# A change to a kernel

A Trainium2 kernel in raw Bass. Each change is traced through the code before it is run; then its result is given, and at the end why.

## The inputs

From the reference program:

~~~python
D_MODEL = 1024
BATCH = 1
SEQ = 512
DEPTH = 1
DN_HEADS = 4
DN_HEAD_DIM = 128
DN_WIDTH = DN_HEADS * DN_HEAD_DIM
CONV_WIDTH = 4
CHUNK = 64
SWA_HEADS = 8
SWA_KV_HEADS = 2
SWA_GROUP = SWA_HEADS // SWA_KV_HEADS
SWA_HEAD_DIM = 64
SWA_WIDTH = SWA_HEADS * SWA_HEAD_DIM
SWA_KV_WIDTH = SWA_KV_HEADS * SWA_HEAD_DIM
WINDOW = 128
MIX_WIDTH = DN_WIDTH + SWA_WIDTH
IN_SIZES = (3 * DN_WIDTH, DN_WIDTH, DN_HEADS, DN_HEADS, SWA_WIDTH, SWA_KV_WIDTH, SWA_KV_WIDTH)
IN_COLS = sum(IN_SIZES)
N_EXPERTS = 32
TOP_K = 4
D_FF = D_MODEL
SWIGLU_ALPHA = 1.702
SWIGLU_LIMIT = 7.0
MOE_BLOCK = 128
EPS = 1e-6
NEG = -1e30
DEPTH_2 = 2
GRID_W = 64
CTX_LEN = 256
Q_BLOCK = 128
ROPE_BASE = 10000.0
NEG_INF = -1e30
MLA_HEADS = 8
MLA_NOPE = 64
MLA_ROPE = 32
MLA_V = 64
MLA_Q_RANK = 256
MLA_KV_RANK = 256
GQA_HEADS = 8
GQA_KV_HEADS = 2
GQA_DIM = 64
WIN_HEADS = 8
WIN_KV_HEADS = 2
WIN_DIM = 64
CONV_CH = 512
CONV_K = 3
AB_MIX = MLA_HEADS * MLA_V + GQA_HEADS * GQA_DIM
AB_IN = sum(AB_SPLIT)
def setup_inputs(seed=0):
    out = dict(first_inputs(seed))
    for name, value in second_inputs(seed + 1).items():
        if name != "x":
            out[name + "_2"] = value
    return out
def setup_inputs(seed=0):
    import zlib
    import numpy as np
    out = dict(_drawn_inputs(seed))
    spreads = {}
    factors = {'norm1_w': 3.921,
     'dn_norm_w': 4.838,
     'q_norm_w': 8.0,
     'k_norm_w': 8.0,
     'sinks': 120.196,
     'b_router': 3.209,
     'b_up': 23.116,
     'b_down': 28.417,
     'mla_cq_gain_2': 8.0,
     'mla_ckv_gain_2': 3.037,
     'mla_q_gain_2': 8.0,
     'mla_k_gain_2': 8.0,
     'gqa_q_gain_2': 8.0,
     'gqa_k_gain_2': 8.0,
     'win_q_gain_2': 8.0,
     'win_k_gain_2': 8.0,
     'win_sink_2': 8.0,
     'norm2_w': 3.029}
    for name, (base, spread) in spreads.items():
        noise = np.random.default_rng([zlib.crc32(name.encode()), seed]).standard_normal(out[name].shape)
        drawn = base * np.exp(spread * noise) if base else spread * noise
        out[name] = jnp.asarray(drawn.astype(out[name].dtype))
    for name, factor in factors.items():
        out[name] = (out[name] * factor).astype(out[name].dtype)
    return out
~~~

## The kernel

This version passes the check below. Parts that the changes do not touch are left out, as marked.

~~~python
import numpy as np
import concourse.bass as bass
from concourse import mybir
from concourse.alu_op_type import AluOpType as ALU
from contextlib import ExitStack
F32 = mybir.dt.float32
I32 = mybir.dt.int32
U32 = mybir.dt.uint32
BF16 = mybir.dt.bfloat16
ACT = mybir.ActivationFunctionType
AX = mybir.AxisListType
EPS = 1e-6
# ... lines 13 to 22 left out
NSLOT_X = NSLOT + 3
# ... lines 24 to 32 left out
    def at(self, n):
        return self.sem, self.base + n
    def here(self):
        self.base = self.n
def constants():
# ... lines 38 to 71 left out
    return {n: np.ascontiguousarray(a, np.float32) for n, a in
            dict(cst0=c0, cst1=c1, cst1b=swa, cst2=c2, cst3=c3).items()}
# ... lines 74 to 76 left out
def emit(nc, D, out, ctx):
    def sem(name):
        return ctx.enter_context(nc.semaphore(name))
# ... lines 80 to 86 left out
    PP = [ctx.enter_context(nc.psum_tensor(f"ps{i}", [128, 1024], F32)) for i in range(4)]
    PS = [PP[b // 2][:, (b % 2) * 512:(b % 2) * 512 + 512] for b in range(8)]
# ... lines 89 to 103 left out
    cst0 = alloc(256)
    ident, ones = cst0[:, 0:128], cst0[:, 128:256]
# ... lines 106 to 121 left out
    MOD = dram("mod_rows", (6144,))
# ... lines 123 to 131 left out
    done, bank, read = {}, {}, {}
# ... lines 133 to 138 left out
            signals[name] = count(name)
        return signals[name]
    def next_stage():
        for c in [pe, dve, act, pool, *signals.values()]:
            c.here()
    def meet(also=(), but=None):
        for e, f in zip(engines, finished):
            if e is not but:
                e.drain().then_inc(*f.up())
        for e in engines:
            for f in finished:
                e.wait_ge(*f.now())
            for t in also:
                e.wait_ge(*t)
    def fill(e, b, key=None):
        if fills[b]:
            e.wait_ge(free[b].sem, fills[b])
        fills[b] += 1
        if key is not None:
            read[key] = free[b], fills[b]
            bank[key] = PS[b]
        return PS[b]
    turn = [0]
    order = list(range(8))
    def next_bank(e, key):
        turn[0] = (turn[0] + 1) % len(order)
        return fill(e, order[turn[0]], key)
    def emptied(key):
        c, n = read[key]
        return c.sem, n
    def empties(key):
        return read[key][0].up()
# ... lines 171 to 176 stand in the diff
            k = i.shape[0]
            r = e.transpose(o, i, ident[0:k, 0:k])
        return r
    loads = []
    def cols(n0, n):
        return lambda v: v.rearrange("p (k n) -> p k n", n=512)[:, :, n0:n0 + n]
    def kp(w):
        return w.rearrange("(k p) n -> p k n", p=128)
    def pk(w):
        return w.rearrange("(p k) n -> p k n", k=8)
    def x512(w):
        return w.rearrange("p (k n) -> p k n", n=512)
    class Block:
        def __init__(self, col, *parts, half=None):
            self.col, self.parts = col, parts
            self.half, self.again = half, half == 1
    def plan():
        whole = iter([0, *range(NTWICE + 1, NWHOLE)])
        twice = iter(range(1, NTWICE + 1))
        joined = iter(range(NJOIN, NMIX))
        halves = iter(range(NMOST, NJOIN, 2))
        mixed = iter(zip(range(NWHOLE, NMOST), range(NMIX, NEXP)))
        for kind in PLAN:
            if kind == "S":
                p = next(whole)
                yield Block(p + NTWICE if p else 0, (0, 128, p))
            if kind == "E":
                p, p2 = next(twice), next(joined)
                yield Block(2 * p - 1, (0, 128, p), half=0)
                yield Block(2 * p, (0, 64, p), (64, 64, p2), half=1)
            if kind == "P":
                p = next(halves)
# ... lines 209 to 219 left out
    joint = {p for i, b in enumerate(blocks) if b.half == 0 for _, _, _, p in both(i)}
# ... lines 221 to 262 left out
    for what, i in expert_steps():
        h = blocks[i].half
        if what == "up" and h is not None:
            for q in range(2 * h, 2 * h + 2):
                for place in dict.fromkeys(p for _, _, _, p in both(i)):
# ... lines 268 to 270 left out
        for q in (range(4) if what == "up" else range(4, 6)):
            for _, _, place in blocks[i].parts:
# ... lines 273 to 308 left out
        at = wide_at + (s - NSLOT) * 4096 if s < NSLOT_X - 1 else wide_at - 4096
        return mem[:, at:at + 4096] if s >= NSLOT else ring[:, s * 4096:(s + 1) * 4096]
    used, landed, before, taken, issued = {}, {}, {}, [0], [0]
    sums = [0] * NSLOT_X
    held = {}
    for n, parts in enumerate(loads):
        before[n] = held.get(slot_of(n), -1)
        held[slot_of(n)] = n
        sums[slot_of(n)] += 16 * len(parts)
        landed[n] = loaded[slot_of(n)].sem, sums[slot_of(n)]
# ... lines 319 to 352 left out
    dcv, dcb, dcc, dx, dc, d1 = [dma_count(n) for n in ("cvec", "b_ada", "cst0", "x", "const", "cst1")]
# ... lines 354 to 371 left out
    def pe_modulation(e):
# ... lines 373 to 384 left out
        for j in range(4):
            i = e.matmul(columns[:, :, j], modrow[:, j * 128:j * 128 + 128], ident[:, 0:128:32], start=True, stop=True)
# ... lines 387 to 396 left out
    def dve_modulation(e):
# ... lines 398 to 405 left out
        e.tensor_copy(modF, PS[7][:, 0:16]).then_inc(*empties("mod_columns"))
        e.wait_ge(*done["rows"])
        e.tensor_copy(VF[:, 0:n_rows], PS[4][:, 0:n_rows]).then_inc(*empties("rows"))
# ... lines 409 to 422 left out
        for k in range(1, 8, 2):
            e.wait_ge(*done["h1", k])
            e.tensor_scalar(H1[:, k, :], PS[k], A1[:, k:k + 1], modF[:, k:k + 1], ALU.mult, ALU.add).then_inc(*empties(("h1", k)))
    def act_modulation(e):
# ... lines 427 to 452 left out
        for k in range(0, 8, 2):
            e.wait_ge(*done["h1", k])
            e.activation(H1[:, k, :], PS[k], ACT.Identity, bias=modF[:, k:k + 1], scale=A1[:, k:k + 1]).then_inc(*empties(("h1", k)))
    def sp_modulation(e):
# ... lines 457 to 462 left out
        e.dma_start(cst0, D["cst0"]).then_inc(*dcc.up(16))
        for _ in range(3):
# ... lines 465 to 506 left out
    groups = [(0, [row_parts(0, 0, 4, D["b_ada"][0, 2048 * g:2048 * g + 2048], MOD[2048 * g:2048 * g + 2048])]) for g in range(1, 3)]
    for places in ([(0, 4, 0, 0)], [(0, 2, 0, 2048), (2, 4, 1, 0)], [(0, 4, 1, 1024)]):
        groups.append((1, [row_parts(r, j0, j1, D["mod_b_2"][l, c0:c0 + 512 * (j1 - j0)], MOD2[l][r, c0:c0 + 512 * (j1 - j0)])
                           for j0, j1, l, c0 in places for r in range(2)]))
    rows_stored = lambda n: 16 * sum(len(groups[q][1]) for q in range(n % 2, n + 1, 2))
    biases_in = lambda n: 16 * sum(len(groups[q][1]) for q in range(n + 1))
    def load_mod_biases(e, n):
        for rows, bias, dst in groups[n][1]:
# ... lines 515 to 522 left out
    def pe_mixer(e):
        sw_squared, probs = signal("sw_squared"), signal("sw_probs")
        def delta():
            for n in range(16):
# ... lines 527 to 530 left out
                o = next_bank(e, ("dn", n))
# ... lines 532 to 535 left out
                if 1 <= n <= 8:
                    o = next_bank(e, ("l2", n - 1))
# ... lines 538 to 541 left out
        def sw_sum(i):
            o = next_bank(e, ("sw_sum", i))
# ... lines 544 to 546 left out
        def scores(h):
            p0, kv = 64 * (h % 2), h // 4
            for n in range(4):
                lo = max(n - 1, 0) * 128
                N = (n + 1) * 128 - lo
                o = next_bank(e, ("sw_s", h, n))
# ... lines 553 to 555 left out
        def turn_probs(h):
            e.wait_ge(*probs.at(h + 1))
            for n in range(4):
                o = next_bank(e, ("sw_t", h, n))
# ... lines 560 to 562 left out
        def values(h):
            p0, kv = 64 * (h % 2), h // 4
            o = next_bank(e, ("sw_v", h))
# ... lines 566 to 576 left out
        for i in range(4):
            o = next_bank(e, ("sw_x", i))
# ... lines 579 to 586 left out
        for i in range(4, 6):
            o = next_bank(e, ("sw_x", i))
# ... lines 589 to 592 left out
        for i in range(4):
            o = next_bank(e, ("abv", i))
# ... lines 595 to 599 left out
        filler = delta()
        next(filler)
        next(filler)
        o = next_bank(e, "cums")
# ... lines 604 to 609 left out
        for h in range(8):
            if h < 7:
                scores(h + 1)
            next(filler, None)
            turn_probs(h)
            next(filler, None)
            values(h)
        for _ in filler:
            pass
    def dve_mixer(e):
# ... lines 620 to 728 left out
        filler = delta()
        next(filler)
        next(filler)
# ... lines 732 to 737 left out
        for h in range(8):
# ... lines 739 to 741 left out
            next(filler, None)
            next(filler, None)
            e.wait_ge(*done["sw_v", h])
            e.tensor_copy(MIX[p0:p0 + 64, 4 + h // 2, :], bank["sw_v", h][p0:p0 + 64, :]).then_inc(*empties(("sw_v", h)))
        for _ in filler:
            pass
    def act_mixer(e):
# ... lines 749 to 806 left out
        filler = delta()
        next(filler)
        next(filler)
# ... lines 810 to 813 left out
        for h in range(8):
            if h < 7:
                scores(h + 1)
            next(filler, None)
# ... lines 818 to 825 left out
            next(filler, None)
        for _ in filler:
# ... lines 828 to 859 left out
    def mod_steps():
        for n in range(len(groups)):
# ... lines 862 to 864 left out
    def pe_mods(e):
        e.wait_ge(*done["cvec"])
        for n, q, k in mod_steps():
# ... lines 868 to 873 left out
            for j in range(4):
                i = e.matmul(o[32 * j:32 * j + 32, :], cvec[:, groups[n][0], 2 * q + k, :], w[:, k, j * 512:j * 512 + 512],
# ... lines 876 to 889 left out
    def pool_mods(e):
        for n, q, k in mod_steps():
            if q == 3 and k:
                e.wait_ge(*emptied(("om", n)))
                for rows, bias, dst in groups[n][1]:
                    e.dma_start(dst, mrow[rows, n % 2, :]).then_inc(*dms[n % 2].up(16))
                if n + 1 < len(groups):
                    load_mod_biases(e, n + 1)
            yield
    def steps(filler, n=1):
        for _ in range(n):
            next(filler, None)
# ... lines 902 to 923 left out
        def at(place):
            p = places.index(place)
            if scan and (p < 7 or p % 4):
                steps(scan)
            steps(mods, at_places.get(place, 0))
# ... lines 929 to 933 left out
    def pe_chunks(e, hp, at):
        at("begin")
        for n, h, i in units_of(hp):
            gm = GM[:, n % 4, :]
            o = next_bank(e, ("gd", hp, n))
# ... lines 939 to 946 left out
        def turn_l(n):
            o = next_bank(e, ("lt", hp, n))
# ... lines 949 to 951 left out
        for n, h, i in units_of(hp):
            kT, qT = QKV[:, 4 + h, tok(i)], QKV[:, h, tok(i)]
            o = next_bank(e, ("vk", hp, n))
            transposes(e, [(o[:, 0:128], QKV[:, 8 + h, tok(i)]), (o[:, 128:256], kT)]).then_inc(*pe.up())
            done["vk", hp, n] = pe.now()
            o = next_bank(e, ("kk", hp, n))
# ... lines 958 to 966 left out
        for lv in range(1, 6):
            for n in range(8):
                o = next_bank(e, ("x1", hp, lv, n))
# ... lines 970 to 978 left out
            for n in range(8):
                o = next_bank(e, ("x2", hp, lv, n))
# ... lines 981 to 989 left out
        for n, h, i in units_of(hp):
            e.wait_ge(*emptied(("x2", hp, 5, n)))
            o = next_bank(e, ("u", hp, n))
            e.matmul(o[:, 0:128], XX[:, n, 128:256], uv(h, i), start=True, stop=True).then_inc(*pe.up())
            done["u", hp, n] = pe.now()
            o = next_bank(e, ("w", hp, n))
# ... lines 996 to 1003 left out
    def dve_chunks(e, hp, at):
        units = units_of(hp)
# ... lines 1006 to 1010 left out
        if hp == 0:
            for u in units[0:4]:
                dve_decays(e, hp, *u)
        at("g3")
        for u in units[4:8]:
# ... lines 1016 to 1018 left out
        for n, h, i in units:
# ... lines 1020 to 1028 left out
            if n % 4 == 3:
# ... lines 1030 to 1033 left out
                e.tensor_tensor(xl, ident.unsqueeze(1).to_broadcast([128, 4, 128]), xl, ALU.subtract).then_inc(*signal("x_left").up())
            if n % 2:
                at(f"k{n}")
        for lv in range(1, 6):
# ... lines 1038 to 1042 left out
            if lv < 5:
                for n, h, i in units[2 * lv - 2:2 * lv]:
# ... lines 1045 to 1056 left out
        for n, h, i in units:
# ... lines 1058 to 1095 left out
    def pool_chunks(e, hp, at):
# ... lines 1097 to 1106 left out
        for n in range(8):
# ... lines 1108 to 1110 left out
            e.tensor_tensor(XX[:, n, 128:256], ident, XX[:, n, 128:256], ALU.subtract).then_inc(*signal("x_right").up())
# ... lines 1112 to 1122 left out
    def pe_scan(e, hp):
        vn_made, state = signal("vn_made"), signal("state")
        ws = lambda a: PS[a][:, 0:128]
        ko = lambda a: PS[a][:, 128:256]
# ... lines 1127 to 1151 left out
        o = next_bank(e, ("o_sum", hp))
# ... lines 1153 to 1162 left out
        for a in range(2):
            o = next_bank(e, ("o_scale", hp, a))
            for k in range(4):
                m = e.matmul(o[:, tok(k)], orn[:, hp, 4 * a + k:4 * a + k + 1].to_broadcast([128, 128]), ident, start=True, stop=True)
# ... lines 1167 to 1169 left out
    def dve_scan(e, hp):
        ws = lambda a: PS[a][:, 0:128]
        ko = lambda a: PS[a][:, 128:256]
# ... lines 1173 to 1276 left out
    nothing = iter(())
# ... lines 1278 to 1340 left out
    def pe_project(e, src, tcs, tag, between=None, begun=None):
        for c in range(2):
# ... lines 1343 to 1348 left out
            for i in tcs:
                if c == 0 and begun:
                    o, ks = bank[tag, c, i], (2, 3)
                else:
                    o, ks = next_bank(e, (tag, c, i)), range(8)
# ... lines 1354 to 1372 left out
    def pe_out1(e):
        def turn_h2(i):
            for g in range(2):
                o = next_bank(e, ("h2t", i, g))
# ... lines 1377 to 1379 left out
        def logits(i):
            o = next_bank(e, ("logit", i))
# ... lines 1382 to 1396 left out
        for l in range(2):
            o = next_bank(e, ("later", l))
# ... lines 1399 to 1401 left out
        o = next_bank(e, "ranks")
# ... lines 1403 to 1406 left out
        o = next_bank(e, "rows")
# ... lines 1408 to 1587 left out
    class Lane:
        def __init__(self, tag):
            (self.x_turned, self.x_copied, self.up, self.glu, self.lin, self.linear, self.gate, self.acted, self.a_turned,
             self.a_copied, self.down, self.y_copied) = [sem(f"{n}_{tag}") for n in (
# ... lines 1592 to 1594 left out
    def pe_turn_x(e, L, i, hh):
# ... lines 1596 to 1598 left out
        transposes(e, [(PS[4][:, q * 128:q * 128 + 128], XG[:, i % 2, (hh * 4 + q) * 128:(hh * 4 + q + 1) * 128])
# ... lines 1600 to 1602 left out
    def pe_up(e, L, i, parts, between):
# ... lines 1604 to 1609 left out
        for n in range(4):
            for c0, rows, x in [(c, r, x) for c0, rows, x, tile in parts for c, r in tiles(c0, rows)]:
                bias_product(e, PS[n], x, n, 0, c0, rows)
        for q in range(4):
# ... lines 1614 to 1619 left out
            for kk in range(2):
                k = 2 * q + kk
                for n in range(4):
                    for c0, rows, wt in wts:
                        m = e.matmul(PS[n][c0:c0 + rows, :], XGT[:, u, k * 128 + c0:k * 128 + c0 + rows], wt[:, kk, n * 512:n * 512 + 512],
# ... lines 1625 to 1627 left out
    def pe_up_half(e, L, i, h, parts, between):
# ... lines 1629 to 1633 left out
        for b, c0, rows, x, tile in parts:
            for g in range(2):
                bias_product(e, PS[2 * g + b], x, 2 * g + h, 0, c0, rows)
        for kh in range(2):
# ... lines 1638 to 1643 left out
            for kk in range(4):
                k = 4 * kh + kk
                for g, whole in ((0, True), (1, True), (0, False), (1, False)):
                    for b, c0, rows, wt in wts:
                        if whole == (b == 0):
                            m = e.matmul(PS[2 * g + b][c0:c0 + rows, :], XGT[:, (a + b) % 2, k * 128 + c0:k * 128 + c0 + rows],
# ... lines 1650 to 1653 left out
    def pe_turn_a(e, L, i, hh):
# ... lines 1655 to 1657 left out
        transposes(e, [(PS[5][:, q * 128:q * 128 + 128], ACTV[:, (hh * 4 + q) * 128:(hh * 4 + q + 1) * 128])
# ... lines 1659 to 1665 left out
    def pe_down(e, L, i, parts, half=None, between=lambda q: None):
        at, copied = acts_of(L, i, half)
        if i:
            e.wait_ge(L.y_copied, 2 * i)
        for n in range(2):
            for c0, rows, x in [(c, r, x) for c0, rows, x, tile in parts for c, r in tiles(c0, rows)]:
                bias_product(e, PS[6 + n], x, n, 1, c0, rows)
        for q in range(2):
# ... lines 1674 to 1679 left out
            for kk in range(4):
                k = 4 * q + kk
                for n in range(2):
                    for c0, rows, wt in wts:
                        m = e.matmul(PS[6 + n][c0:c0 + rows, :], at[:, k * 128 + c0:k * 128 + c0 + rows], wt[:, kk, n * 512:n * 512 + 512],
# ... lines 1685 to 1687 left out
    def dve_copy_x(e, L, i, hh, ups=None):
# ... lines 1689 to 1692 left out
        e.tensor_copy(XGT[:, i % 2, hh * 512:hh * 512 + 512], PS[4]).then_inc(L.x_copied, 1)
    def dve_swiglu(e, L, i):
# ... lines 1695 to 1697 left out
        for n in range(2):
            c = slice(n * 512, n * 512 + 512)
            e.tensor_scalar(T1[:, c], PS[n], 7.0, None, ALU.min).then_inc(L.glu, 1)
        for n in range(2):
            c = slice(n * 512, n * 512 + 512)
            e.tensor_scalar(T2[:, c], PS[2 + n], 7.0, -7.0, ALU.min, ALU.max).then_inc(L.lin, 1)
# ... lines 1704 to 1710 left out
    def dve_copy_a(e, L, i, hh):
# ... lines 1712 to 1714 left out
        e.tensor_copy(ACTT[:, hh * 512:hh * 512 + 512], PS[5]).then_inc(L.a_copied, 1)
    def dve_copy_a_half(e, L, i, h, b):
# ... lines 1717 to 1722 left out
        at = Y[:, (a + 1) % 2, :] if b else ACTT
        e.tensor_copy(at[:, h * 512:h * 512 + 512], PS[5]).then_inc(L.a_copied, 1)
# ... lines 1725 to 1731 left out
    def act_copy_y(e, L, i):
# ... lines 1733 to 1735 left out
        for n in range(2):
            e.activation(Y[:, i % 2, n * 512:n * 512 + 512], PS[6 + n], ACT.Copy).then_inc(L.y_copied, 1)
# ... lines 1738 to 1751 left out
    sequence = list(dict.fromkeys(p for b in blocks for _, _, p in b.parts))
    last_block = {p: i for i, b in enumerate(blocks) for _, _, p in b.parts}
# ... lines 1754 to 1774 left out
    def pe_experts(e):
# ... lines 1776 to 1792 left out
        for what, i in expert_steps():
            h, ps = blocks[i].half, [p for _, _, p in blocks[i].parts]
# ... lines 1795 to 1812 left out
            elif what == "up":
                pe_up_half(e, main, i, h, both_parts(i), beside_up)
                for kh in range(2):
                    give_back({p for _, _, _, p in both(i)}, 2 * h + kh, (main.up, 4 * i + 2 * kh + 2))
# ... lines 1817 to 1977 left out
    with nc.Block() as block:
        @block.tensor
        def _(e):
            pe_extras(e)
        @block.vector
        def _(e):
            dve_extras(e)
        @block.scalar
        def _(e):
            act_extras(e)
        @block.gpsimd
        def _(e):
            pool_extras(e)
        @block.sync
        def _(e):
# ... lines 1993 to 2013 left out
    R = lambda at, *dims: spare[:, at:at + int(np.prod(dims))].rearrange("p (a n) -> p a n", n=dims[1])
# ... lines 2015 to 2034 left out
    def pe_adaln_turn(e, l, i, xn, ready):
        e.wait_ge(*ready)
        for g in range(2):
            o = next_bank(e, ("ht", l, i, g))
# ... lines 2039 to 2093 left out
    def whole(filler):
        for _ in filler:
            pass
    def pe_pairs_t(e, tag, src, H, tcs):
        for h in range(H // 2):
            for g in range(0, len(tcs), 4):
                part = tcs[g:g + 4]
                o = next_bank(e, (tag, h, g))
# ... lines 2102 to 2109 left out
    def pe_twice_t(e, tag, src, H, tcs):
        for h in range(H):
            for g in range(0, len(tcs), 4):
                part = tcs[g:g + 4]
                o = next_bank(e, (tag, h, g))
# ... lines 2115 to 2123 left out
    def rows_product(e, HT, w, n0, n, i, key):
        o = next_bank(e, key)
        products(e, o[:, 0:n], [(HT[:, k, tok(i)], w[:, k, n0:n0 + n]) for k in range(8)]).then_inc(*pe.up())
        done[key] = pe.now()
    def features_product(e, HT, w, n0, lo, n, key):
        o = next_bank(e, key)
# ... lines 2130 to 2135 left out
    def pe_layer1(e):
# ... lines 2137 to 2145 left out
        m2, w2 = take()
        w1, w2 = x512(w1), x512(w2)
        e.wait_ge(*landed[m1])
        e.wait_ge(*landed[m2])
        for i in (4, 5):
            projections(i)
        pe_adaln_turn(e, 0, 0, eights(XN[:, 0, :]), signal("rows_normed").at(1))
        for i in range(4):
            if i < 3:
                pe_adaln_turn(e, 0, i + 1, eights(XN[:, (i + 1) % 2, :]), signal("rows_normed").at(i + 2))
            projections(i)
        used[m1] = used[m2] = pe.now()
        m, w = take()
        w = x512(w)
        e.wait_ge(*landed[m])
        for i in range(4):
            for lo, n in span:
                features_product(e, HT, w, i * 128, lo, n, ("cq", i, lo))
        used[m] = pe.now()
        for a in range(2):
            e.wait_ge(*signal("cq_squared").at(2 * (a + 1)))
            for lo, n in span:
                o = next_bank(e, ("cq_sum", a, lo))
                products(e, o[:, 0:n], [(ones, cq_sq[:, i, lo:lo + n]) for i in range(2)]).then_inc(*pe.up())
                done["cq_sum", a, lo] = pe.now()
        for c in range(2):
            m, w = take()
            w = x512(w)
            e.wait_ge(*landed[m])
            for i in range(4):
                for lo, n in span:
                    features_product(e, HT, w, i * 128, lo, n, ("gate", c * 4 + i, lo))
            used[m] = pe.now()
# ... lines 2179 to 2184 stand in the diff
            for k in range(4):
                u = i % 2 * 4 + k
                e.wait_ge(*dyg[u].at(16 * (i // 2 + 1)))
                if k == 0:
                    e.tensor_scalar(acc, YG[:, u, :], GT[:, i, 0:1], None, ALU.mult).then_inc(*dve.up())
                else:
                    e.wait_ge(*dve.now())
                    e.scalar_tensor_tensor(acc, YG[:, u, :], GT[:, i, k:k + 1], acc, ALU.mult, ALU.add).then_inc(*dve.up())
                done["yg", i, k] = dve.now()
            e.wait_ge(*dve.now())
            if i == 0:
                e.wait_ge(*dgr.at(16))
            e.tensor_tensor(acc, acc, GR, ALU.mult).then_inc(*dve.up())
            e.wait_ge(*dve.now())
            e.tensor_tensor(X[:, i, :], X[:, i, :], acc, ALU.add).then_inc(*dve.up())
            done["combined", i] = dve.now()
        def sums(i):
            e.wait_ge(*emptied(("gq", i)))
            e.wait_ge(*emptied(("gkv", i)))
            head_sums(e, GQ[:, i, :], 8, 64, stats[:, 10 * i:10 * i + 8])
            head_sums(e, GKV[:, i, 0:128], 2, 64, stats[:, 10 * i + 8:10 * i + 10])
        def norms(i):
            st = stats[:, 10 * i:10 * i + 10]
            whole(head_scale(e, GQ[:, i, :], 8, 64, gains[:, 192:256], 0.125, st[:, 0:8]))
            if i < 4:
                whole(rope(e, GQ[:, i, :], 8, 64, 0, 16, i, True))
            whole(head_scale(e, GKV[:, i, 0:128], 2, 64, gains[:, 256:320], 1.0, st[:, 8:10]))
            if i < 4:
                whole(rope(e, GKV[:, i, 0:128], 2, 64, 0, 16, i, True))
        dve_scales(e, 0)
        e.wait_ge(*done["scales", 0])
        dve_adaln_turn(e, 0, 4, HT)
        dve_adaln_turn(e, 0, 5, HT)
# ... lines 2218 to 2226 left out
        for i in tiles:
            sums(i)
# ... lines 2229 to 2301 left out
        for i in range(4):
            for k in range(4):
                n, u = i * 4 + k, i % 2 * 4 + k
                if i >= 2:
                    e.wait_ge(*done["yg", i - 2, k])
                e.indirect_dma_start(YG[:, u, :], None, YD,
                                     bass.IndirectOffsetOnAxis(ap=DEST[:, n:n + 1], axis=0)).then_inc(*dyg[u].up(16))
    QT, KT = R(0, 4, 768), R(3072, 2, 768)
    PTM = [b[:, 0:3072].rearrange("p (k n) -> p k n", n=512) for b in (spare[:, 4608:], slot(1))]
    PTC = [b[:, 3072:3584].rearrange("p (k n) -> p k n", n=256) for b in (spare[:, 4608:], slot(1))]
    n_late = n_first + 7
    assert slot_of(n_late) == 1
    pe_layer1(nc.tensor)
    dve_layer1(nc.vector)
    act_layer1(nc.scalar)
    pool_layer1(nc.gpsimd)
    load_on(nc.sync, n_late)
    meet()
    next_stage()
    class Heads:
        def __init__(self, tag, groups, rate):
            self.tag, self.groups, self.units = tag, groups, []
            for g, grp in enumerate(groups):
                for n, u in enumerate(grp[0]):
                    self.units.append((g, n == len(grp[0]) - 1) + u)
            self.sums = {}
            todo = []
            for x, u in enumerate(self.units):
                self.sums[x], todo = todo[:rate], todo[rate:]
                if x and self.units[x - 1][1]:
                    todo += self.of(x - 1)
            self.sums["end"] = todo + self.of(len(self.units) - 1)
# ... lines 2334 to 2340 stand in the diff
            g, end, q, ks = units[x][:4]
            if x >= 2:
                e.wait_ge(*exped.at(x - 1))
            for k, at in ks:
                m = e.matmul(PP[x % 2][:, at:at + k.shape[1]], q, k, start=True, stop=True)
            m.then_inc(*pe.up())
            done[A.tag, "score", x] = pe.now()
        def turn_probs(x):
            n = units[x][5]
            e.wait_ge(*scaled.at(x + 1))
            if x:
                e.wait_ge(*copied.at(x))
            transposes(e, [(PP[2][:, k * 128:k * 128 + 128], PB[:, x % 2, k * 128:k * 128 + 128]) for k in range(n // 128)]).then_inc(*pe.up())
            done[A.tag, "turn", x] = pe.now()
        def values(sums):
            for g, j, x, k, v, c0, c1 in sums:
                bufs, vals = A.groups[g][1], A.groups[g][2]
                if j == 0:
                    e.wait_ge(*copied.at(x + 1))
                    if g:
                        e.wait_ge(*taken_.at(g))
                for a in range(2):
                    m = e.matmul(PS[6][64 * a:64 * a + 64, c0:c1], v[a], bufs[a][:, k, c0:c1], start=(j == 0), stop=(j == len(vals) - 1))
                if j == len(vals) - 1:
                    m.then_inc(*pe.up())
# ... lines 2366 to 2371 stand in the diff
            values(A.sums[x])
            if x:
                turn_probs(x - 1)
            steps(filler, rate)
        turn_probs(len(units) - 1)
        values(A.sums["end"])
        whole(filler)
    def dve_attention(e, A, PB, filler, rate):
        units = A.units
        def masks(x):
            p = PP[x % 2]
            for n, (m, at) in enumerate(units[x][6]):
                e.wait_ge(*(dve.now() if n else done[A.tag, "score", x]))
                e.tensor_tensor(p[:, at:at + 128], p[:, at:at + 128], m, ALU.add).then_inc(*dve.up())
        def soften(x):
            lo, n, sink = units[x][4], units[x][5], units[x][7]
            m = sb[:, x % 2 * 8:x % 2 * 8 + 8]
            e.wait_ge(*done[A.tag, "score", x])
            e.wait_ge(*dve.now())
            if x >= 2:
                e.wait_ge(*signal("scaled").at(x - 1))
            e.tensor_reduce(m[:, 0:1], PP[x % 2][:, lo:lo + n], AX.X, ALU.max).then_inc(*dve.up())
            e.wait_ge(*dve.now())
            if sink is not None:
                e.tensor_scalar(m[:, 0:1], m[:, 0:1], sink, -1.0, ALU.max, ALU.mult).then_inc(*dve.up())
            else:
                e.tensor_scalar(m[:, 0:1], m[:, 0:1], -1.0, None, ALU.mult).then_inc(*dve.up())
            done[A.tag, "max", x] = dve.now()
        def scale(x):
            n, sink = units[x][5], units[x][7]
            m = sb[:, x % 2 * 8:x % 2 * 8 + 8]
            e.wait_ge(*signal("exped").at(x + 1))
# ... lines 2404 to 2409 left out
            e.tensor_scalar(PB[:, x % 2, 0:n], PB[:, x % 2, 0:n], m[:, 3:4], None, ALU.mult).then_inc(*signal("scaled").up())
        def values(sums):
            for g, j, x, k, v, c0, c1 in sums:
                if j == len(A.groups[g][2]) - 1:
                    n, dst = A.groups[g][3], A.groups[g][4]
                    e.wait_ge(*done[A.tag, "values", g])
                    e.tensor_tensor(dst, dst, PS[6][:, 0:n], ALU.mult).then_inc(*signal("values_taken").up())
        masks(0)
        soften(0)
        for x in range(len(units)):
            if x + 1 < len(units):
                masks(x + 1)
                soften(x + 1)
            steps(filler, rate)
            scale(x)
            values(A.sums[x])
            steps(filler, rate)
        values(A.sums["end"])
        whole(filler)
    def act_attention(e, A, PB, filler, rate):
        units = A.units
        def exponentials(x):
            lo, n, sink = units[x][4], units[x][5], units[x][7]
            m = sb[:, x % 2 * 8:x % 2 * 8 + 8]
            e.wait_ge(*done[A.tag, "max", x])
            if x >= 2:
                e.wait_ge(*done[A.tag, "turn", x - 2])
            e.activation(PB[:, x % 2, 0:n], PP[x % 2][:, lo:lo + n], ACT.Exp, bias=m[:, 0:1], accum_out=m[:, 1:2]).then_inc(*signal("exped").up())
            if sink is not None:
                e.activation(m[:, 2:3], m[:, 0:1], ACT.Exp, bias=sink).then_inc(*signal("sunk").up())
        def copy_probs(x):
            g, end, c, places, a = units[x][0], units[x][1], units[x][8], units[x][9], units[x][10]
            e.wait_ge(*done[A.tag, "turn", x])
            if g >= 2:
                e.wait_ge(*done[A.tag, "values", g - 2])
            for k0, k1, to in places:
                m = e.activation(A.groups[g][1][a][:, to:to + k1 - k0, c * 128:c * 128 + 128],
                                 PP[2][:, k0 * 128:k1 * 128].rearrange("p (k n) -> p k n", n=128), ACT.Copy)
            m.then_inc(*signal("probs_copied").up())
        for x in range(len(units)):
            exponentials(x)
            steps(filler, rate)
            if x:
                copy_probs(x - 1)
            steps(filler, rate)
        copy_probs(len(units) - 1)
        whole(filler)
    def no_filler():
        return iter(())
    half = lambda h: slice(64 * (h % 2), 64 * (h % 2) + 64)
    def dense(H, qs, kts, vals, tile):
        groups = []
        for m in range(H // 2):
# ... lines 2463 to 2470 left out
            groups.append((main, PTM, [(j, both(j), 0, 512) for j in range(6)], 512, GTE[:, tile + m, 0:512]))
            groups.append((late, PTC, [(j, both(4 + j), 0, 256) for j in range(2)], 256, GTE[:, tile + m, 512:768]))
        return groups
    gq_ = GQ.rearrange("p a n -> p (a n)")
    PB, LK1 = [gq_[:, a * 1536:a * 1536 + 1536].rearrange("p (a n) -> p a n", n=768) for a in range(2)]
# ... lines 2476 to 2509 left out
    def pe_latent(e, hh):
        for what, i in latent_order():
            if what == "pause":
                yield
            elif what == "q":
                o = fill(e, 7, ("lq", hh, i))
                if i == 0 and hh == 0:
                    e.wait_ge(*landed[m_latent])
                products(e, o[:, 0:384], [(CQ[:, k, tok(i)], wq[:, k, hh * 384:hh * 384 + 384]) for k in range(2)]).then_inc(*pe.up())
                done["lq", hh, i] = pe.now()
            elif what == "kv":
                o = fill(e, 7, ("lkv", hh, i))
                products(e, o, [(CQ[:, 2 + k, tok(i)], wkv[:, k, hh * 512:hh * 512 + 512]) for k in range(2)]).then_inc(*pe.up())
                done["lkv", hh, i] = pe.now()
                if hh == 1:
                    used[m_latent] = pe.now()
            elif what in ("norm_q", "norm_k"):
                for _ in range(norm_pauses(i)):
                    yield
            elif what in ("turn_q", "turn_k"):
                src = QA if what == "turn_q" else KA
                o = fill(e, 7, (what, hh, i))
                e.wait_ge(*signal("latent_normed").at(2 * i + 1 + (what == "turn_k")))
                transposes(e, [(o[0:96, h * 128:h * 128 + 128], src[:, i % 2, h * 96:h * 96 + 96]) for h in range(4)]).then_inc(*pe.up())
                done[what, hh, i] = pe.now()
# ... lines 2535 to 2563 left out
    def act_latent(e, hh):
        for what, i in latent_order():
            if what == "pause":
                yield
            elif what == "q":
                e.wait_ge(*done["lq", hh, i])
                if i >= 2:
                    e.wait_ge(*done["turn_q", hh, i - 2])
                e.activation(QA[:, i % 2, :], bank["lq", hh, i][:, 0:384], ACT.Copy).then_inc(*empties(("lq", hh, i)))
            elif what == "kv":
                kv = bank["lkv", hh, i].rearrange("p (h d) -> p h d", d=128)
                e.wait_ge(*done["lkv", hh, i])
                if i >= 2:
                    e.wait_ge(*done["turn_k", hh, i - 2])
                e.activation(KA[:, i % 2, :].rearrange("p (h d) -> p h d", d=96)[:, :, 0:64], kv[:, :, 0:64], ACT.Copy).then_inc(*signal("ka_copied").up())
                e.activation(LV[hh][:, i, :].rearrange("p (h d) -> p h d", d=64), kv[:, :, 64:128], ACT.Copy).then_inc(*empties(("lkv", hh, i)))
            elif what == "root":
                e.wait_ge(*done["latent_mean", hh, i])
                e.activation(stats[:, 0:16], stats[:, 0:16], ACT.Sqrt).then_inc(*signal("root").up())
            elif what in ("norm_q", "norm_k"):
                for _ in range(norm_pauses(i)):
                    yield
            elif what == "turn_q":
                e.wait_ge(*done["turn_q", hh, i])
                e.activation(LQ[hh][0:96, :, tok(i)], PS[7][0:96, :].rearrange("p (h n) -> p h n", n=128), ACT.Copy).then_inc(*empties(("turn_q", hh, i)))
            elif what == "turn_k":
                e.wait_ge(*done["turn_k", hh, i])
                for a in range(2):
                    m = e.activation(LK[hh][a][0:96, :, tok(i)], PS[7][0:96, a * 256:a * 256 + 256].rearrange("p (h n) -> p h n", n=128), ACT.Copy)
                m.then_inc(*empties(("turn_k", hh, i)))
    def pool_latent(e, hh):
        for what, i in latent_order():
            if what == "kv":
                if i >= 2:
                    e.wait_ge(*done["turn_k", hh, i - 2])
                e.tensor_copy(KA[:, i % 2, :].rearrange("p (h d) -> p h d", d=96)[:, :, 64:96],
# ... lines 2600 to 2606 stand in the diff
    load_on(nc.sync, n_late)
    meet()
    next_stage()
    def mla(hh):
        return Heads(f"mla{hh}", dense(4, lambda h: LQ[hh][0:96, h, :], lambda h: LK[hh][h // 2][0:96, h % 2, :],
                                       lambda h, k: LV[hh][:, k, h * 64:h * 64 + 64], hh * 2), 2)
    mla0, mla1 = mla(0), mla(1)
    pe_attention(nc.tensor, mla0, PB, pe_latent(nc.tensor, 1), 2)
    dve_attention(nc.vector, mla0, PB, dve_latent(nc.vector, 1), 2)
    act_attention(nc.scalar, mla0, PB, act_latent(nc.scalar, 1), 2)
    pool_latent(nc.gpsimd, 1)
    load_on(nc.sync, n_late)
    meet()
    next_stage()
    pe_attention(nc.tensor, mla1, PB, no_filler(), 2)
    dve_attention(nc.vector, mla1, PB, no_filler(), 2)
    act_attention(nc.scalar, mla1, PB, no_filler(), 2)
    nc.sync.wait_ge(*done["mla1", "values", len(mla1.groups) - 1])
    meet()
    next_stage()
    GR, GC = R(0, 1, 1024)[:, 0, :], R(1024, 1, 1024)[:, 0, :]
    TM, XN = R(2048, 2, 512), R(3072, 2, 1024)
    top[0] = mark
    PQ = alloc(4, 512)
    PKV = alloc(6, 256)
    UP = alloc(4, 514)
    top[0] = mark + 6144
    MT = alloc(8, 512)
    YF = alloc(2, 512)
    GR1 = alloc(1024)
    assert top[0] <= mark + 14016
    HT = alloc(8, 768, at=wide_at)
# ... lines 2639 to 2658 left out
        e.wait_ge(*done["scales", 1])
        for i in range(6):
            e.wait_ge(*done["out2", "x", 1, i])
            act_adaln_rows(e, 1, i, i, XN, i - 2 if i >= 2 else None)
            if i:
                act_adaln_turn(e, 1, i - 1, HT)
        act_adaln_turn(e, 1, 5, HT)
    pe_out2(nc.tensor)
    dve_out2(nc.vector)
    act_out2(nc.scalar)
    load_on(nc.sync, len(loads))
    meet()
    next_stage()
    def pe_layer2(e):
        m, w = take()
        w = x512(w)
        e.wait_ge(*landed[m])
        for i in range(4):
            rows_product(e, HT, w, 0, 512, i, ("pq", i))
        used[m] = pe.now()
        m, w = take()
        w = x512(w)
        e.wait_ge(*landed[m])
        for i in range(6):
            rows_product(e, HT, w, 0, 256, i, ("pkv", i))
        used[m] = pe.now()
        for c in range(5):
            m, w = take()
            w = x512(w)
            e.wait_ge(*landed[m])
            for i in range(4):
                features_product(e, HT, w, i * 128, 0, 512, ("cd", c, i))
            used[m] = pe.now()
# ... lines 2692 to 2697 stand in the diff
                whole(head_scale(e, PQ[:, i, :], 8, 64, gains[:, 320:384], 0.125, stats[:, 12 + 8 * i:20 + 8 * i]))
                whole(rope(e, PQ[:, i, :], 8, 64, 0, 16, i, True))
            whole(head_scale(e, PKV[:, i, 0:128], 2, 64, gains[:, 384:448], 1.0, stats[:, 2 * i:2 * i + 2]))
            if i < 4:
                whole(rope(e, PKV[:, i, 0:128], 2, 64, 0, 16, i, True))
        for i in range(6):
            e.wait_ge(*emptied(("pkv", i)))
            if i < 4:
                e.wait_ge(*emptied(("pq", i)))
                head_sums(e, PQ[:, i, :], 8, 64, stats[:, 12 + 8 * i:20 + 8 * i])
            head_sums(e, PKV[:, i, 0:128], 2, 64, stats[:, 2 * i:2 * i + 2])
        e.wait_ge(*dve.now())
        e.tensor_scalar(stats[:, 0:44], stats[:, 0:44], 1.0 / 64, EPS, ALU.mult, ALU.add).then_inc(*dve.up())
        done["win_mean"] = dve.now()
        e.wait_ge(*signal("root").at(1))
        e.reciprocal(stats[:, 0:44], stats[:, 0:44]).then_inc(*dve.up())
        for c in range(3):
            for i in range(4):
                n = 4 * c + i
                if c == 2:
                    e.wait_ge(*done["cd", 2, i])
                    e.wait_ge(*emptied(("cd", 1, i)))
                    e.tensor_tensor(UP[:, i, 1:513], UP[:, i, 1:513], bank["cd", 2, i], ALU.mult).then_inc(*empties(("cd", 2, i)))
                if n % 2 == 0:
                    norms(n // 2)
        e.drain().then_inc(*signal("win_normed").up())
        done["win_normed"] = signal("win_normed").now()
        for i in range(4):
            y = YF[:, i % 2, :]
            e.wait_ge(*emptied(("cd", 2, i)))
            for j in range(3):
                cw = VF[:, r_c2 + j * 4 + i:r_c2 + j * 4 + i + 1]
                uv = UP[:, i, j:j + 512]
# ... lines 2731 to 2765 left out
        act_twice_t(e, "wkt", 2, KT, range(6))
    def pool_layer2(e):
        e.memset(UP, 0.0).then_inc(*signal("up_zero").up())
    QT, KT = R(0, 4, 512), R(2048, 2, 768)
    pe_layer2(nc.tensor)
    dve_layer2(nc.vector)
    act_layer2(nc.scalar)
    pool_layer2(nc.gpsimd)
    load_on(nc.sync, len(loads))
    meet()
    next_stage()
    assert slot_of(len(loads) - 3) == 2
    ht = HT.rearrange("p a n -> p (a n)")
    PTW = [b[:, 0:3072].rearrange("p (k n) -> p k n", n=512) for b in (ht, ht[:, 3072:], spare[:, 5120:], slot(2))]
    PB = R(3584, 2, 768)
    wmp, wmn = c3[:, 384:512], c3[:, 512:640]
    def windows():
        groups = []
        for m in range(4):
            units = []
            for a, n in [(a, n) for a in range(2) for n in range(4)]:
                q, k = QT[half(a), m, :], KT[half(a), m // 2, :]
                lo, hi = max(n - 1, 0), min(n + 2, 4)
                L = (hi - lo) * 128
                at = 512 - L
                masks = ([(wmp, at)] if n else []) + ([(wmn, 384)] if n < 3 else [])
                units.append((q[:, n * 128:n * 128 + 128], [(k[:, lo * 128:hi * 128], at), (k[:, 512:768], 512)], at, L + 256,
                              masks, sinkr[:, 8 + 2 * m + a:9 + 2 * m + a], n, [(0, hi - lo, lo), (hi - lo, hi - lo + 2, 4)], a))
            v = lambda j: (PKV[:, j, 128 + 64 * (m // 2):192 + 64 * (m // 2)],) * 2
            vals = [(j, v(j), 0, 512) for j in (4, 5)] \
                + [(j, v(j), max(j - 1, 0) * 128, min(j + 2, 4) * 128) for j in range(4)]
            bufs = PTW[0:2] if m % 2 == 0 else PTW[2:4]
# ... lines 2798 to 2804 stand in the diff
    next_stage()
    TM = YF
    do = dma_count("out")
    pe_project(nc.tensor, MT, range(4), "out3")
    nc.vector.wait_ge(*dgl.at(16))
    dve_project(nc.vector, range(4), "out3", lambda i: X[:, i, :], lambda i: GR1, TM)
    for i in range(4):
        nc.sync.wait_ge(*done["out3", "x", 1, i])
        nc.sync.dma_start(out[0, i * 128:i * 128 + 128, :], X[:, i, :]).then_inc(*do.up(16))
    nc.sync.wait_ge(*do.now())
_INS = ['x', 'c', 'w_ada', 'b_ada', 'norm1_w', 'w_in', 'conv_w', 'a_log', 'dt_bias', 'dn_norm_w', 'q_norm_w',
        'k_norm_w', 'sinks', 'w_out', 'norm2_w', 'w_router', 'b_router', 'w_up', 'b_up', 'w_down', 'b_down', 'c_2',
        'ctx_2', 'c_ctx_2', 'mod_w_2', 'mod_b_2', 'ab_w_in_2', 'ab_w_out_2', 'mla_cq_gain_2', 'mla_ckv_gain_2',
        'mla_w_uq_2', 'mla_w_ukv_2', 'mla_q_gain_2', 'mla_k_gain_2', 'gqa_q_gain_2', 'gqa_k_gain_2', 'cd_w_in_2',
        'cd_w_out_2', 'win_q_gain_2', 'win_k_gain_2', 'win_sink_2', 'conv_w_2']
def build(nc, arrays):
    D = {}
    for n, a in arrays.items():
        D[n] = nc.dram_tensor("in_" + n, a.shape, F32, kind="ExternalInput").ap()
    out = nc.dram_tensor("out_0", (1, 512, 1024), F32, kind="ExternalOutput").ap()
    program(nc, D, out)
def kernel(**inputs):
    import concourse.bacc as _bacc
    from concourse.bass_utils import run_bass_kernel_spmd as _run
    nc = _bacc.Bacc("TRN2", target_bir_lowering=False, num_devices=1)
    arrays = {n: np.ascontiguousarray(inputs[n]) for n in _INS}
    arrays.update(constants())
    build(nc, arrays)
    r = _run(nc, [{"in_" + n: a for n, a in arrays.items()}], core_ids=[0])
    return r.results[0]["out_0"]
~~~

## The check

Each version is built for the chip and then run in the instruction-level simulator with its race detector on. The run must end, and the outputs must be finite and agree with the reference within bounds. A version can fail by a data race, a semaphore race, a deadlock, NaN or inf, wrong values, a read of memory that it has not written, or a refusal by the build. The simulator fills memory that was never written with NaN and refuses most reads of bytes that still belong to an earlier tile.

## Change 1, to the kernel above

~~~diff
--- before.py
+++ after.py
@@ -171,6 +171,10 @@
     def products(e, o, pairs, start=True, stop=True):
         for n, (l, r) in enumerate(pairs):
             i = e.matmul(o, l, r, start=(start and n == 0), stop=(stop and n == len(pairs) - 1))
+        return i
+    def idle_products(e, o, n):
+        for _ in range(n):
+            i = e.matmul(o[:, 0:256], ident, cst0, start=True, stop=True)
         return i
     def transposes(e, items):
         for o, i in items:
@@ -2179,6 +2183,8 @@
         e.wait_ge(*signal("gqa_normed").at(1))
         pe_pairs_t(e, "qt", lambda i: GQ[:, i, :], 8, range(6))
         pe_twice_t(e, "kt", lambda i: GKV[:, i, 0:128], 2, range(6))
+        o = next_bank(e, "idle1")
+        idle_products(e, o, 7).then_inc(*empties("idle1"))
     def dve_layer1(e):
         def combine(i):
             acc = ACC[:, i % 2, :]
@@ -2334,7 +2340,7 @@
         def of(self, x):
             g = self.units[x][0]
             return [(g, j, x) + v for j, v in enumerate(self.groups[g][2])]
-    def pe_attention(e, A, PB, filler, rate):
+    def pe_attention(e, A, PB, filler, rate, idle={}):
         exped, scaled, copied, taken_ = [signal(n) for n in ("exped", "scaled", "probs_copied", "values_taken")]
         units = A.units
         def score(x):
@@ -2366,6 +2372,11 @@
                     done[A.tag, "values", g] = pe.now()
         score(0)
         for x in range(len(units)):
+            if x + 1 in idle:
+                taken_by = sum(j == len(A.groups[g][2]) - 1 for y in range(x) for g, j, *_ in A.sums[y])
+                if taken_by:
+                    e.wait_ge(*taken_.at(taken_by))
+                idle_products(e, PS[6], idle[x + 1])
             if x + 1 < len(units):
                 score(x + 1)
             steps(filler, rate)
@@ -2600,7 +2611,8 @@
                               KR[:, i, :].unsqueeze(1).to_broadcast([128, 4, 32])).then_inc(*signal("kr_copied").up())
     gqa = Heads("gqa", dense(8, lambda h: QT[half(h), h // 2, :], lambda h: KT[half(h), h // 4, :],
                              lambda h, k: GKV[:, k, 128 + 64 * (h // 4):192 + 64 * (h // 4)], 4), 2)
-    pe_attention(nc.tensor, gqa, PB, pe_latent(nc.tensor, 0), 1)
+    idle = {x + 1: 1 for x in range(3, len(gqa.units) - 1) if not gqa.sums[x - 1] and not gqa.sums[x]}
+    pe_attention(nc.tensor, gqa, PB, pe_latent(nc.tensor, 0), 1, idle)
     dve_attention(nc.vector, gqa, PB, dve_latent(nc.vector, 0), 1)
     act_attention(nc.scalar, gqa, PB, act_latent(nc.scalar, 0), 1)
     pool_latent(nc.gpsimd, 0)
@@ -2692,6 +2704,8 @@
         e.wait_ge(*signal("win_normed").at(1))
         pe_pairs_t(e, "wqt", lambda i: PQ[:, i, :], 8, range(4))
         pe_twice_t(e, "wkt", lambda i: PKV[:, i, 0:128], 2, range(6))
+        o = next_bank(e, "idle2")
+        idle_products(e, o, 7).then_inc(*empties("idle2"))
     def dve_layer2(e):
         def norms(i):
             if i < 4:
@@ -2798,7 +2812,7 @@
             groups.append((units, bufs, vals, 512, MT[:, m, :]))
         return groups
     win = Heads("win", windows(), 1)
-    pe_attention(nc.tensor, win, PB, no_filler(), 1)
+    pe_attention(nc.tensor, win, PB, no_filler(), 1, {2: 3})
     dve_attention(nc.vector, win, PB, no_filler(), 1)
     act_attention(nc.scalar, win, PB, no_filler(), 1)
     meet()
~~~

### Trace

1. Hunks in order.
- Helper `idle_products(e, o, n)`: n matmuls into `o[:, 0:256]`, stationary `ident`, moving `cst0`, each `start=True, stop=True`; returns the last.
- End of `pe_layer1`: `next_bank(e, "idle1")`, seven idle matmuls, last one increments `empties("idle1")`.
- `pe_attention` gets `idle={}`; at listed x+1 it may wait on `values_taken`, then writes `PS[6]` columns 0:256.
- gqa passes a dict built from empty `sums` slots, value 1 each.
- End of `pe_layer2`: the same as layer 1 under "idle2".
- win passes `{2: 3}`.

2. Operands. `cst0 = alloc(256)`, with `ident, ones = cst0[:, 0:128], cst0[:, 128:256]`, so `cst0` is 128 x 256 fp32. The contraction is 128, M is 128, N is 256: 1024 bytes, half of one 2 KiB bank. The output is PSUM and both inputs are SBUF, which suits TensorE. Who writes `cst0`? `e.dma_start(cst0, D["cst0"])` in the modulation stage. Both halves are used later under these names: `transposes` reads `ident`, and `("cq_sum", a, lo)` multiplies by `ones` in layer 1. Could later storage overlay it? The later resets that are printed are `top[0] = mark` and `mark + 6144`; the line defining `mark` is left out, but `ident` must still be intact for the wqt and wkt transposes. The `ones` half has the same allocation, so the operand is written and the reads add no write to SBUF.

3. "idle1" in layer 1. `fill` does `e.wait_ge(free[b].sem, fills[b])`, then `fills[b] += 1` and `read[key] = free[b], fills[b]`. Before it, qt makes 4 x 2 = 8 fills (H//2 = 4; tiles 0-3 and 4-5) and kt makes 2 x 2 = 4. With eight banks in turn, the idle bank's previous holder is the fifth qt fill. Its consumer's release is awaited before the first idle matmul, so no reader shares the bank. Is every fill paid back? The seventh matmul carries `empties("idle1")`, one increment for one fill. Without it the next fill of that bank would wait for ever; with it the count agrees.

4. Does a PE increment on a `free` semaphore make a semaphore race? Say the bank has had k fills. PE waits for k, so all k consumer increments have happened; then PE raises it to k+1. Another engine waiting for the older value k through `emptied` is already satisfied when PE adds, and no increment from another engine can be outstanding. The next fill waits for k+1, which only the idle matmul supplies. TensorE matmuls complete in program order (the Trainium skill, TensorE page), so the increment on the seventh covers the other six.

5. Rotation shift. `turn[0]` advances by one extra, so later `next_bank` calls land elsewhere. The printed consumers use `bank[key]`, `emptied(key)` and `empties(key)`, which follow the move. The fixed banks are used by attention: scores in PP[0] and PP[1] (banks 0-3), turned probabilities in PP[2] (4-5), values in PS[6], latent work through `fill(e, 7, ...)`. If idle1 got bank 7, the first latent fill waits for a value already supplied by PE. `meet()` also drains every engine before the fixed banks are taken. The consumers in `out2` are partly left out, so an absolute bank there cannot be excluded; nothing printed shows one.

6. gqa idle places. `Heads` at rate 2: `sums[x]` takes two entries, and only afterwards is the ended group appended. The unit counts in `dense` are left out; for illustration take an end at unit 7. At x = 8 six entries are appended; `sums[9]`, `sums[10]`, `sums[11]` hold two each; `sums[12]` is empty unless more was appended. At the first allowed place x = 3, empty `sums[2]` and `sums[3]` mean no values are in progress. Can an idle matmul fall inside an open accumulation in PS[6]? An empty `sums[x-1]` means todo was empty when that slot was made, so every queued group had all its entries placed by x-2. The idle comes before `values(A.sums[x])`, which is empty too. No group is open, and this holds whatever the unit counts are.

7. Is DVE finished with PS[6]? `taken_by` counts entries with `j == len(...) - 1` in `sums[0..x-1]`, that is, the closed groups. DVE's multiply reading `PS[6][:, 0:n]` increments `values_taken` once per group, in group order. `taken_.at(taken_by)` therefore covers the last reader. The base is common with the existing `taken_.at(g)` wait. With `taken_by` 0, no group has been read this stage and the previous stage is closed by `meet()`. The race on bank 6 is closed.

8. Could the new wait deadlock? PE waits at x, before `score(x+1)`, for DVE work at iteration y <= x-2. DVE there needs `masks(y+1)` and `soften(y+1)`, hence score y+1 <= x-1, already issued. It needs `exped` for y, which needs "turn" y-2, and the values matmuls of y: all behind PE. The fillers run two steps per iteration on all three engines; PE has issued 2x steps against at most 2(x-1) needed by DVE. ACT's `copy_probs` waits for `values, g-2`, also issued. No edge reaches the instructions PE holds back.

9. Values after an idle. The idle sets `has_written` bits and leaves `ident @ cst0` data. The following group begins at j = 0 with `start=True` over columns 0:512 (main) or 0:256 (late), each half on its own two quadrants. The Trainium skill's PSUM page says that such a matmul clears the bank's bits in its quadrants and overwrites. For late groups DVE reads `0:n` with n = 256, so nothing stale is read.

10. win: key 2 means x = 1. `taken_by` covers `sums[0]`, which is empty at rate 1, giving 0 and no wait. Three matmuls go into PS[6] after the `meet()`. Group 0 ends only after eight units, and its first value has range 0:512 with start, which wipes the residue. mla0 and mla1 pass no `idle`, so `x + 1 in {}` is false.

11. "idle2": wqt gives 4 fills and wkt 2 x 2 = 4, eight in all, so the previous holder is the first wqt fill, released by its consumer. The balance is as in steps 3 and 4, and `meet()` follows before PS[6] is used.

12. Forecast. The riskiest new access is the idle write to PS[6] between gqa groups; the empty-slot condition excludes open sums, and `e.wait_ge(*taken_.at(taken_by))` closes the DVE read. A small doubt stays with the shifted bank rotation in left-out lines. The version is expected to pass.

Verdict before the run: it passes the check (chance of passing: 91 in 100).

### Result

The version passed the check. It also gave the right result on a Trainium2 chip.

## Why change 1 passed

A near version failed with a data race:

~~~text
PsumBankConflict: PSUM bank conflict (core 0): Activation READ(ps2) and the earlier PE WRITE(ps2) both use PSUM bank 5, partitions 0-31, and nothing orders them: the earlier instruction is PE instruction #4466 and engine Activation is only synchronized with PE instructions through #4465.
Prior Instruction I-18154 :  PE Matmult out=[dt.float32@ps2_set+768:[[1024, 128], [1, 256]]] in=[dt.float32@mem_set:[[32400, 128], [1, 256]], dt.float32@mem_set:[[32400, 128], [1, 128]]] start_tensor_calc=True stop_tensor_calc=True tile_size=(128, 128) tile_position=(0, 0) 
[cut]
~~~

From that version to this one:

~~~diff
--- before.py
+++ after.py
@@ -2374,5 +2374,8 @@
         for x in range(len(units)):
             if x + 1 in idle:
-                idle_products(e, PP[2][:, 768:1024], idle[x + 1])
+                taken_by = sum(j == len(A.groups[g][2]) - 1 for y in range(x) for g, j, *_ in A.sums[y])
+                if taken_by:
+                    e.wait_ge(*taken_.at(taken_by))
+                idle_products(e, PS[6], idle[x + 1])
             if x + 1 < len(units):
                 score(x + 1)
~~~

The most fragile place is the idle matmul inside `pe_attention`, because it writes a fixed bank outside `fill`. In the passing version it writes `PS[6]`, whose only reader in this stage is DVE's `e.tensor_tensor(dst, dst, PS[6][:, 0:n], ...)`. `taken_by` counts the groups closed in `sums[0..x-1]`, and `e.wait_ge(*taken_.at(taken_by))` holds PE until DVE has taken all of them. The condition `not gqa.sums[x - 1] and not gqa.sums[x]` keeps gqa's idle matmul out of an open accumulation, and each later group starts with `start=(j == 0)`.

The near version wrote `PP[2][:, 768:1024]` with no wait. Those columns lie in bank 5. A six-block turn fills columns 0:768, so ACT's `copy_probs` reads columns 512:768 of the same bank. The bytes are disjoint but the bank is shared. The message says Activation is synchronized only through PE #4465, while the idle write is #4466. Likely #4465 is the turn that `copy_probs` waits for, in the gqa stage: win's idle stands before its first turn. `turn_probs` itself waits with `copied.at(x)`; the near idle matmul had no such wait.

The deciding rule, that two engines may not use one bank and quadrant unordered, comes from the message, and the Trainium skill's PSUM page agrees.

The trace in hindsight. The forecast was right. Step 7 decided it, with step 6: the wait on `values_taken` covers every closed group, and the empty slots exclude an open one. Recounted: the idle1 fill follows 8 + 4 = 12 fills, so its bank was last held by the fifth; idle2 follows 4 + 4 = 8, so by the first; DVE's filler need up to y = x-2 is 2x-3, within the 2x steps that PE has issued. Step 2 left the value of `mark` open and step 5 the consumers in `out2`; both rested on left-out lines, and the pass with the right result on the chip settles them for this build. Step 6 took its unit count only as an illustration.

To carry over. When filler matmuls are added to a fixed PSUM bank, find every other engine that reads or writes any column of that bank and check that a wait that covers its last access, or `meet()` with no access since, stands before the filler, and that its next access waits for the filler or a later matmul. Check too that no accumulation group is open there.
